# A change to a kernel

A Trainium2 kernel in Tile. Each change is traced through the code before it is run; then its result is given, and at the end why.

## The inputs

From the reference program:

~~~python
D_MODEL = 1024
BATCH = 1
SEQ = 256
DEPTH = 2
HEAD_DIM = 64
A_HEADS = 4
A_CONFIGS = ((128, 1), (512, 4), (2048, 16))
B_HEADS = 4
B_KV_HEADS = 2
B_WINDOW = 128
ROPE_THETA = 150000.0
C_HEADS = 8
C_KV_HEADS = 2
CMP_BLOCK = 32
CMP_STRIDE = 16
CMP_HIDDEN = 256
SEL_BLOCK = 64
SEL_TOPK = 16
C_WINDOW = 512
BLOCK = 128
REL_BUCKETS = 32
REL_MAX_DIST = 2048
D_FF = 4 * D_MODEL
MIX_WIDTH = (A_HEADS + B_HEADS + C_HEADS) * HEAD_DIM
DN_ALPHA = (2 * DEPTH) ** 0.25
DN_BETA = (8 * DEPTH) ** -0.25
LN_EPS = 1e-5
NEG = -1e30
FORCE = 1e4
IN_WIDTHS = (
    A_HEADS * HEAD_DIM, A_HEADS * HEAD_DIM, A_HEADS * HEAD_DIM,
    B_HEADS * HEAD_DIM, B_KV_HEADS * HEAD_DIM, B_KV_HEADS * HEAD_DIM,
    C_HEADS * HEAD_DIM,
    C_KV_HEADS * HEAD_DIM, C_KV_HEADS * HEAD_DIM,
    C_KV_HEADS * HEAD_DIM, C_KV_HEADS * HEAD_DIM,
    C_KV_HEADS * HEAD_DIM, C_KV_HEADS * HEAD_DIM,
    C_HEADS * 3,
)
N_IN = sum(IN_WIDTHS)
_drawn_inputs = setup_inputs
def setup_inputs(seed: int = 0) -> dict:
    key = jax.random.key(seed)
    ks = jax.random.split(key, 16)
    f32 = jnp.float32
    nrm = lambda k, shape, s: jax.random.normal(k, shape, f32) * s
    return {
        "x": nrm(ks[0], (BATCH, SEQ, D_MODEL), 1.0),
        "c": nrm(ks[1], (BATCH, D_MODEL), 1.0),
        "positions": jnp.broadcast_to(jnp.arange(SEQ, dtype=jnp.int32), (BATCH, SEQ)),
        "w_in": nrm(ks[2], (DEPTH, D_MODEL, N_IN), D_MODEL ** -0.5),
        "w_out": nrm(ks[3], (DEPTH, MIX_WIDTH, D_MODEL), DN_BETA * MIX_WIDTH ** -0.5),
        "rel_bias": nrm(ks[4], (REL_BUCKETS, A_HEADS + C_HEADS), 0.2),
        "sinks": nrm(ks[5], (DEPTH, B_HEADS), 1.0),
        "cmp_pos": nrm(ks[6], (DEPTH, 2, CMP_BLOCK, HEAD_DIM), 0.1),
        "cmp_w1": nrm(ks[7], (DEPTH, 2, CMP_BLOCK * HEAD_DIM, CMP_HIDDEN), (CMP_BLOCK * HEAD_DIM) ** -0.5),
        "cmp_w2": nrm(ks[8], (DEPTH, 2, CMP_HIDDEN, HEAD_DIM), CMP_HIDDEN ** -0.5),
        "mlp_w1": nrm(ks[9], (DEPTH, D_MODEL, D_FF), D_MODEL ** -0.5),
        "mlp_w2": nrm(ks[10], (DEPTH, D_FF, D_MODEL), DN_BETA * D_FF ** -0.5),
        "ada_w": nrm(ks[11], (DEPTH, D_MODEL, 6 * D_MODEL), 0.1 * D_MODEL ** -0.5),
        "ada_b": nrm(ks[12], (DEPTH, 6 * D_MODEL), 0.01),
        "ln_g": 1.0 + nrm(ks[13], (DEPTH, 2, D_MODEL), 0.02),
        "ln_b": nrm(ks[14], (DEPTH, 2, D_MODEL), 0.02),
    }
def setup_inputs(seed=0):
    import zlib
    import numpy as np
    out = dict(_drawn_inputs(seed))
    spreads = {}
    factors = {'rel_bias': 4.184, 'sinks': 8.0, 'cmp_pos': 5.082, 'ada_b': 4.644}
    for name, (base, spread) in spreads.items():
        noise = np.random.default_rng([zlib.crc32(name.encode()), seed]).standard_normal(out[name].shape)
        drawn = base * np.exp(spread * noise) if base else spread * noise
        out[name] = __import__('jax').numpy.asarray(drawn.astype(out[name].dtype))
    for name, factor in factors.items():
        out[name] = (out[name] * factor).astype(out[name].dtype)
    return out
~~~

## The kernel

This version passes the check below.

~~~python
import math
from contextlib import ExitStack
import numpy as np
import concourse.bass as bass
import concourse.tile as tile
from concourse import mybir
from concourse._compat import with_exitstack
F32 = mybir.dt.float32
F32R = mybir.dt.float32r
I32 = mybir.dt.int32
AF = mybir.ActivationFunctionType
OP = mybir.AluOpType
AX = mybir.AxisListType
PSUM = bass.MemoryType.PSUM
DRAM = bass.MemoryType.DRAM
S, D, DEPTH, FF, N_IN = 256, 1024, 2, 4096, 2584
KC = D // 128
NCMP = 15
BIG = 1e30
LN_EPS = 1e-5
RT2 = math.sqrt(2.0)
GELU_C = math.sqrt(2.0 / math.pi)
NTOE = 384
_c = lambda o, n=64: list(range(o, o + n))
T_TILES = (
    [_c(1792, 128), _c(1920, 128), _c(2048, 128), _c(2304, 128)]
    + [_c(1280 + 64 * g) + _c(1280 + 64 * (g + 4)) for g in range(4)]
    + [_c(768 + 64 * t) + _c(768 + 64 * (t + 2)) for t in range(2)]
    + [_c(1024, 128), _c(0, 128), _c(128, 128), _c(256, 128), _c(384, 128)]
)
VC_COLS = _c(2176, 128) + _c(2432, 128) + _c(2560, 24)
VAB_COLS = _c(512, 256) + _c(1152, 128)
NVC, NVAB = len(VC_COLS), len(VAB_COLS)
_FIRST = [c for t in T_TILES[:10] for c in t] + VC_COLS
NFIRST = len(_FIRST)
_LATE = [("t10", 0, 8, T_TILES[10]), ("vab0", 0, 4, VAB_COLS), ("vab1", 4, 4, VAB_COLS),
         ("t11", 0, 8, T_TILES[11] + T_TILES[12]), ("t13", 0, 8, T_TILES[13] + T_TILES[14])]
CHUNKS = [[(f"k{k}", k, 1, _FIRST) for k in range(KC)] + _LATE,
          [("vc0", 0, 4, VC_COLS), ("vc1", 4, 4, VC_COLS)]
          + [(f"t{t}", 0, 8, T_TILES[t] + T_TILES[t + 1]) for t in (0, 2, 4, 6, 8)] + _LATE]
CHUNK_OFF = [{}, {}]
for _l in range(DEPTH):
    _o = 0
    for _n, _k0, _nk, _cols in CHUNKS[_l]:
        CHUNK_OFF[_l][_n] = (_o, _nk, len(_cols))
        _o += 128 * _nk * len(_cols)
W_IN_SIZE = _o
MIX_ROWS = ([r for g in range(4) for r in _c(512 + 64 * g) + _c(512 + 64 * (g + 4))]
            + [r for t in range(2) for r in _c(256 + 64 * t) + _c(256 + 64 * (t + 2))]
            + _c(0, 256))
ADA = {1: (1024, 1536, 0, 512), 2: (4096, 4608, 3072, 3584)}
GATE = {3: 2048, 4: 5120}
def _consts():
    i = np.arange(128)
    ident = np.eye(128, dtype=np.float32)
    swap64 = np.zeros((128, 128), np.float32)
    swap64[(i + 64) % 128, i] = 1.0
    swap32 = np.zeros((128, 128), np.float32)
    swap32[i ^ 32, i] = 1.0
    dist = 128 + i[:, None] - np.arange(256)[None, :]
    maskb = np.where((dist >= 0) & (dist <= 127), 0.0, BIG).astype(np.float32)
    q = np.arange(256).reshape(2, 128).T
    valid = (16 * np.arange(16)[None, None, :] + 31 <= q[:, :, None]) & (np.arange(16) < NCMP)
    cmask = np.where(valid, 0.0, BIG).astype(np.float32).reshape(128, 32)
    cval = valid.astype(np.float32).reshape(128, 32)
    half = 32
    freq = (np.float32(150000.0) ** (-np.arange(half, dtype=np.float32) / half)).astype(np.float32)
    frq = freq[i % 32][:, None]
    sgn = np.where(i % 64 < 32, -1.0, 1.0).astype(np.float32)[:, None]
    mhalf = np.full((128, 1), -0.5, np.float32)
    sel = (i[:, None] % 32 == np.arange(32)[None, :]).astype(np.float32)
    vmask = (i[:, None] // 16 == np.arange(8)[None, :]).astype(np.float32)
    return np.concatenate([ident, swap64, swap32, maskb, cmask, cval, frq, sgn, mhalf, sel, vmask], axis=1)
def _onehot():
    d = (NTOE - 1 - 127) - np.arange(NTOE) + 0
    d = 255 - np.arange(NTOE)
    dd = np.maximum(d, 1).astype(np.float32)
    large = 16 + (np.log(dd / 16) / math.log(2048 / 16) * 16).astype(np.int32)
    b = np.where(d < 16, np.maximum(d, 0), np.minimum(large, 31))
    out = np.zeros((33, 2, NTOE), np.float32)
    ok = d >= 0
    for g in range(2):
        out[b[ok], g, np.nonzero(ok)[0]] = -1.0
        out[32, g, ~ok] = BIG
    cnt = ((d <= 128).astype(np.float32) + (d % 4 == 0) + (d % 16 == 0)).astype(np.float32)
    a = np.where(cnt > 0, -np.log(np.maximum(cnt, 1)), BIG)
    out[32, 0] = np.where(ok, a, BIG)
    return out
CO = dict(ident=0, swap64=128, swap32=256, maskb=384, cmask=640, cval=672, frq=704, sgn=705, mhalf=706, sel=707, vmask=739)
NCO = 747
P1 = dict(c=0, ab0=8, sel2=24)
NP1 = 26
P2 = dict(ab=0, ln=48, pos=96, w2=160, sink=672)
NP2 = 680
@with_exitstack
def trunk_kernel(ctx: ExitStack, tc: tile.TileContext, a):
    nc = tc.nc
    pool = lambda name, bufs=1, **k: ctx.enter_context(tc.tile_pool(name=name, bufs=bufs, **k))
    cst = pool("cst")
    big = pool("big")
    raw = pool("raw", 4)
    spl = pool("spl", 4)
    att = pool("att")
    wk = pool("wk", 3)
    sm = pool("sm", 3)
    ps = pool("ps", 2, space=PSUM)
    dr = pool("dr", space=DRAM)
    p1 = cst.tile([128, NP1], F32, name="p1")
    nc.sync.dma_start(p1, a["p1"])
    def rawload(src, n=2048):
        t = raw.tile([128, 2048], F32, name="raw", tag="raw")
        nc.sync.dma_start(t[:, :n], src)
        return t
    def flat(src, off, n):
        return bass.AP(tensor=src.tensor, offset=src.offset + off, ap=[[n, 128], [1, n]])
    co = cst.tile([128, NCO], F32, name="co")
    ident = co[:, 0:128]
    sw64, sw32 = co[:, 128:256], co[:, 256:384]
    cc = lambda k, n: co[:, CO[k]:CO[k] + n]
    p2 = cst.tile([128, NP2], F32, name="p2")
    pp = lambda k, o, n: p2[:, P2[k] + o:P2[k] + o + n]
    se = cst.tile([128, 3, KC], F32, name="se")
    cT = p1[:, 0:KC]
    nc.scalar.activation(se[:, 0], cT, AF.Exp, scale=-1.0)
    nc.vector.tensor_scalar(se[:, 0], se[:, 0], 1.0, None, op0=OP.add)
    nc.vector.reciprocal(se[:, 1], se[:, 0])
    nc.vector.tensor_tensor(se[:, 2], cT, se[:, 1], op=OP.mult)
    silu = se[:, 2]
    crep = cst.tile([128, KC, 32], F32, name="crep")
    nc.vector.tensor_copy(crep, se[:, 2][:, :, None].to_broadcast([128, KC, 32]))
    hT = big.tile([128, 2, KC, S], F32R, name="hT")
    ones = cst.tile([128, 32], F32, name="ones")
    nc.vector.memset(ones, 1.0)
    ROUND = {}
    def gemv_mm(gv, t, kc, j, cols, width, start, stop):
        nc.tensor.matmul(gv[32 * j:32 * j + 32, :width], crep[:, kc, :], t[:, cols:cols + width],
                         start=start, stop=stop, tile_position=(0, 32 * j), skip_group_check=True)
    def parts(t, n):
        hi = spl.tile([128, 1024], F32R, name="whi")[:, :n]
        lo = spl.tile([128, 1024], F32R, name="wlo")[:, :n]
        nc.scalar.activation(hi, t, AF.Copy)
        nc.vector.tensor_tensor(lo, t, hi.bitcast(F32), op=OP.subtract)
        return hi, lo
    def split(t, rows, n):
        out = []
        for i in range(0, rows, 1024 // n):
            step = min(1024 // n, rows - i)
            hi, lo = parts(t[:, i * n:(i + step) * n], step * n)
            out += [(hi[:, k * n:(k + 1) * n], lo[:, k * n:(k + 1) * n]) for k in range(step)]
        return out
    def gemv(l, r, dve=False):
        gate = r in GATE
        w = 256 if gate else 512
        nk = 2 if gate else 1
        if dve:
            acc = [att.tile([128, D], F32, name="qk", tag="qk", bufs=3) for _ in range(1 if gate else 2)]
        else:
            gv = ps.tile([128, 512], F32, name="gv", tag="gv", bufs=1)
        for st in range(KC // nk):
            t = rawload(a["adag"][l, r - 3, st] if gate else a["ada"][l, r - 1, st])
            for k in range(nk):
                kc = st * nk + k
                if dve:
                    for i, ac in enumerate(acc):
                        src = t[:, (k + i) * D:(k + i + 1) * D]
                        if kc == 0:
                            nc.vector.tensor_scalar(ac, src, silu[:, kc:kc + 1], None, op0=OP.mult)
                        else:
                            nc.vector.scalar_tensor_tensor(ac, src, silu[:, kc:kc + 1], ac, op0=OP.mult, op1=OP.add)
                    continue
                for j in range(4):
                    gemv_mm(gv, t, kc, j, (k * 4 + j) * w, w, kc == 0, kc == KC - 1)
            yield
        if dve:
            gv = ps.tile([128, 512], F32, name="gv", tag="gv", bufs=1)
            for j in range(4):
                nc.tensor.matmul(gv[32 * j:32 * j + 32, :w], ones,
                                 acc[j * w // D][:, j * w % D:j * w % D + w], start=True, stop=True,
                                 tile_position=(0, 32 * j), skip_group_check=True)
        rs = wk.tile([128, 512], F32, name="rs", tag="tmp")
        nc.scalar.activation(rs[:, :w], gv[:, :w], AF.Copy)
        if gate:
            abg = wk.tile([128, 512], F32, name="abg", tag="tmp")[:, :256]
            g0 = a["abg"]
            nc.sync.dma_start(abg, bass.AP(tensor=g0.tensor, offset=g0.offset + (l * 2 + r - 3) * D,
                                           ap=[[256, 4], [0, 32], [1, 256]]))
            nc.vector.scalar_tensor_tensor(rs[:, :256], rs[:, :256], 1.0, abg, op0=OP.add, op1=OP.add)
            gd = dr.tile([4, 256], F32, name=f"gd{l}{r}")
            nc.sync.dma_start(gd, rs[0:128:32, :256])
            G = big.tile([128, D], F32, name=f"G{r}")
            nc.sync.dma_start(G, bass.AP(tensor=gd.tensor, offset=gd.offset, ap=[[0, 128], [1, D]]))
            ROUND[l, r] = G
            return
        tp = ps.tile([128, 4, 128], F32, name="tp", tag="pt", bufs=1)
        for i in range(4):
            nc.tensor.transpose(tp[:, i, :], rs[:, i * 128:(i + 1) * 128], ident)
        md = sm.tile([128, 4, 4], F32, name="md")
        ab = {(0, 2): 0, (1, 1): 1, (1, 2): 2}[l, r]
        nc.vector.tensor_tensor(md, tp[:, :, 0:128:32],
                                pp("ab", 16 * ab, 16).rearrange("p (i j) -> p i j", i=4), op=OP.add)
        sb = sm.tile([128, 2, 4, 2], F32, name="sb", bufs=3)
        gam = pp("ln", 16 * ab, 8).rearrange("p (i j) -> p i j", i=4)
        bet = pp("ln", 16 * ab + 8, 8).rearrange("p (i j) -> p i j", i=4)
        nc.vector.scalar_tensor_tensor(sb[:, 0], md[:, :, 0:2], 1.0, gam, op0=OP.add, op1=OP.mult)
        nc.vector.scalar_tensor_tensor(sb[:, 1], md[:, :, 0:2], 1.0, bet, op0=OP.add, op1=OP.mult)
        nc.vector.tensor_tensor(sb[:, 1], sb[:, 1], md[:, :, 2:4], op=OP.add)
        ROUND[l, r] = sb
    fill = []
    def filler(k):
        for _ in range(k):
            while fill:
                try:
                    next(fill[0])
                    break
                except StopIteration:
                    fill.pop(0)
    def first_h(kc):
        gv = ps.tile([128, 512], F32, name="gv", tag="gv", bufs=1)
        t = rawload(a["ada0"][kc])
        for k in range(KC):
            for s in range(2):
                j = 2 * (k % 2) + s
                gemv_mm(gv, t, k, j, (k * 2 + s) * 128, 128, k < 2, k >= KC - 2)
        rs = wk.tile([128, 512], F32, name="rs", tag="tmp")
        nc.scalar.activation(rs[:, :128], gv[:, :128], AF.Copy)
        nc.tensor.matmul(gv[:, 256:258], rs[:, :128], p1[:, 24:26], start=True, stop=True)
        md = sm.tile([128, 2], F32, name="md0")
        nc.vector.scalar_tensor_tensor(md[:, 0:1], gv[:, 256:257], 1.0, p1[:, 8 + 2 * kc:9 + 2 * kc],
                                       op0=OP.add, op1=OP.add)
        nc.vector.tensor_tensor(md[:, 1:2], gv[:, 257:258], p1[:, 9 + 2 * kc:10 + 2 * kc], op=OP.add)
        if kc % 2 == 0:
            nc.sync.dma_start(xT[:, kc:kc + 2], a["xT"][:, kc:kc + 2])
        h32 = wk.tile([128, 512], F32, name="h32", tag="tmp")[:, :S]
        nc.vector.tensor_scalar(h32, xT[:, kc], md[:, 0:1], md[:, 1:2], op0=OP.mult, op1=OP.add)
        nc.scalar.activation(hT[:, 0, kc], h32, AF.Copy)
        nc.vector.tensor_tensor(hT[:, 1, kc], h32, hT[:, 0, kc].bitcast(F32), op=OP.subtract)
    def first_chunk(kc, prs, vs):
        off, _, n = CHUNK_OFF[0][f"k{kc}"]
        t = rawload(flat(a["w_in"][0], off, n), n)
        ws = [parts(t[:, :768], 768), parts(t[:, 768:n], n - 768)]
        for pr, o in enumerate(prs):
            hi, lo = ws[pr // 3]
            for i in range(2):
                c = slice((2 * pr % 6 + i) * 128, (2 * pr % 6 + i + 1) * 128)
                nc.tensor.matmul(o[:, i], hi[:, c], hT[:, 0, kc], start=kc == 0 and i == 0, stop=False,
                                 skip_group_check=True)
                nc.tensor.matmul(o[:, i], hi[:, c], hT[:, 1, kc], start=False, stop=False, skip_group_check=True)
                nc.tensor.matmul(o[:, i], lo[:, c], hT[:, 0, kc], start=False, stop=kc == KC - 1,
                                 skip_group_check=True)
        hi, lo = (w[:, 512:] for w in ws[1])
        for b, o in enumerate(vs):
            v_mm(o, b, kc, hi, lo)
    def wchunk(l, name):
        off, nk, n = CHUNK_OFF[l][name]
        t = rawload(flat(a["w_in"][l], off, nk * n), nk * n)
        return split(t, nk, n)
    def t_pair(w, n=2):
        o = ps.tile([128, n, S], F32, name="mm", tag="mm")
        for i in range(n):
            c = slice(i * 128, (i + 1) * 128)
            for kc in range(KC):
                hi, lo = w[kc]
                nc.tensor.matmul(o[:, i], hi[:, c], hT[:, 0, kc], start=kc == 0, stop=False, skip_group_check=True)
                nc.tensor.matmul(o[:, i], hi[:, c], hT[:, 1, kc], start=False, stop=False, skip_group_check=True)
                nc.tensor.matmul(o[:, i], lo[:, c], hT[:, 0, kc], start=False, stop=kc == KC - 1,
                                 skip_group_check=True)
        return o
    def v_mm(o, b, kc, hi, lo):
        t = slice(b * 128, (b + 1) * 128)
        nc.tensor.matmul(o, hT[:, 0, kc, t], hi, start=kc == 0, stop=False)
        nc.tensor.matmul(o, hT[:, 0, kc, t], lo, start=False, stop=False)
        nc.tensor.matmul(o, hT[:, 1, kc, t], hi, start=False, stop=kc == KC - 1)
    def v_tile(ws, b, n):
        o = ps.tile([128, n], F32, name="mmv", tag="mm")
        for kc in range(KC):
            v_mm(o, b, kc, *ws[kc])
        return o
    def normalise(b, halves, G, lnb, last):
        r = wk.tile([128, D], F32, name="r", bufs=2)
        st = sm.tile([128, 2, 6], F32, name="st")
        for h in range(2):
            s = slice(h * 512, (h + 1) * 512)
            tmp = wk.tile([128, 512], F32, name="tmp", tag="tmp")
            nc.vector.tensor_tensor(tmp, halves[h], G[:, s], op=OP.mult)
            nc.vector.scalar_tensor_tensor(r[:, s], x[:, b, s], RT2, tmp, op0=OP.mult, op1=OP.add)
            nc.vector.bn_stats(st[:, h], r[:, s])
        mv = sm.tile([128, 2], F32, name="mv")
        nc.vector.bn_aggr(mv, st)
        ve = sm.tile([128, 2], F32, name="ve")
        nc.vector.tensor_scalar(ve[:, 0:1], mv[:, 1:2], LN_EPS, None, op0=OP.add)
        nc.gpsimd.tensor_tensor(ve[:, 1:2], ve[:, 0:1], cc("mhalf", 1), op=OP.pow)
        nc.vector.tensor_scalar(r[:, :512], r[:, :512], mv[:, 0:1], ve[:, 1:2], op0=OP.subtract, op1=OP.mult)
        nc.vector.scalar_tensor_tensor(ve[:, 0:1], mv[:, 0:1], -1.0, ve[:, 1:2], op0=OP.mult, op1=OP.mult)
        nc.scalar.activation(r[:, 512:], r[:, 512:], AF.Identity, bias=ve[:, 0:1], scale=ve[:, 1:2])
        eng = nc.vector if last else nc.gpsimd
        for h in range(2):
            s = slice(h * 512, (h + 1) * 512)
            eng.tensor_tensor(x[:, b, s], r[:, s], lnb[:, 0, s], op=OP.mult)
            eng.tensor_tensor(x[:, b, s], x[:, b, s], lnb[:, 1, s], op=OP.add)
            if last:
                nc.sync.dma_start(a["out"][0, b * 128:(b + 1) * 128, s], x[:, b, s])
        return r
    def load_ln(l, s):
        t = big.tile([128, 2, D], F32, name="lnb", bufs=1)
        for i, k in enumerate(("ln_g", "ln_b")):
            src = a[k]
            nc.sync.dma_start(t[:, i], bass.AP(tensor=src.tensor, offset=src.offset + (2 * l + s) * D,
                                               ap=[[0, 128], [1, D]]))
        return t
    def make_h(b, r, sb):
        t = slice(b * 128, (b + 1) * 128)
        for jj in range(2):
            tp = ps.tile([128, 4, 128], F32, name="tp", tag="pt", bufs=1)
            for i in range(4):
                nc.tensor.transpose(tp[:, i, :], r[:, (jj * 4 + i) * 128:(jj * 4 + i + 1) * 128], ident)
            h32 = wk.tile([128, 512], F32, name="h32", tag="tmp")
            h3 = h32.rearrange("p (k t) -> p k t", k=4)
            for i in range(4):
                s_, b_ = sb[:, 0, i, jj:jj + 1], sb[:, 1, i, jj:jj + 1]
                if i % 2:
                    nc.scalar.activation(h3[:, i], tp[:, i], AF.Identity, bias=b_, scale=s_)
                else:
                    nc.vector.tensor_scalar(h3[:, i], tp[:, i], s_, b_, op0=OP.mult, op1=OP.add)
            ks = slice(jj * 4, jj * 4 + 4)
            nc.scalar.activation(hT[:, 0, ks, t], h3, AF.Copy)
            nc.vector.tensor_tensor(hT[:, 1, ks, t], h3, hT[:, 0, ks, t].bitcast(F32), op=OP.subtract)
    bias = cst.tile([128, 12, 256], F32, name="bias")
    cosT = cst.tile([128, S], F32, name="cosT")
    sinT = cst.tile([128, S], F32, name="sinT")
    flip = cst.tile([128, 128], F32, name="flip")
    def bias_rows():
        one = raw.tile([128, 2048], F32, name="raw", tag="raw")
        oh = one[:33, :2 * NTOE].rearrange("p (g n) -> p g n", g=2)
        nc.sync.dma_start(oh, a["oh"])
        nc.sync.dma_start(flip, a["flip"])
        rb = cst.tile([33, 12], F32, name="rb")
        nc.vector.memset(rb, 1.0)
        nc.sync.dma_start(rb[0:32, :], a["rel_bias"])
        out = []
        for g, (h0, n) in enumerate(((0, 4), (4, 8))):
            o = ps.tile([128, 512], F32, name="bt", tag="gv", bufs=1)
            nc.tensor.matmul(o[:n, :NTOE], rb[:, h0:h0 + n], oh[:, g, :], start=True, stop=True)
            v = wk.tile([128, 512], F32, name="bv", tag="tmp")[:8, :NTOE]
            nc.vector.tensor_copy(v[:n], o[:n, :NTOE])
            d = dr.tile([8, NTOE], F32, name=f"bd{g}")
            nc.sync.dma_start(d[:n], v[:n])
            out.append(d)
        return out
    def bias_tables(bd):
        for g, h0, n in ((1, 4, 4), (1, 8, 4), (0, 0, 4)):
            d = bd[g]
            t = new_P().rearrange("p h k -> p (h k)")
            nc.sync.dma_start(t.rearrange("p (h k) -> p h k", h=n),
                              bass.AP(tensor=d.tensor, offset=d.offset + (4 * NTOE if h0 == 8 else 0),
                                      ap=[[1, 128], [NTOE, n], [1, 256]]))
            for i in range(0, n, 2):
                o = ps.tile([128, 512], F32, name="bt", tag="gv", bufs=1)
                nc.tensor.matmul(o, flip, t[:, i * 256:(i + 2) * 256], start=True, stop=True)
                nc.vector.tensor_copy(bias[:, h0 + i:h0 + i + 2, :].rearrange("p h k -> p (h k)"), o)
                yield
    def rope_tables():
        pi32 = att.tile([128, S], I32, name="pi32", tag="pTc", bufs=2)
        src = a["positions"]
        nc.sync.dma_start(pi32, bass.AP(tensor=src.tensor, offset=src.offset, ap=[[0, 128], [1, S]]))
        t = new_P()
        an, k, f = t[:, 0], t[:, 1], t[:, 2]
        nc.vector.tensor_copy(an, pi32)
        nc.vector.tensor_scalar(an, an, cc("frq", 1), None, op0=OP.mult)
        magic = 1.5 * 2 ** 23
        nc.vector.tensor_scalar(k, an, 1.0 / (2 * math.pi), magic, op0=OP.mult, op1=OP.add)
        nc.vector.tensor_scalar(k, k, magic, None, op0=OP.subtract)
        c1 = 6.28125
        c2 = float(np.round((2 * math.pi - c1) * 2 ** 20) / 2 ** 20)
        c3 = 2 * math.pi - c1 - c2
        for c in (c1, c2, c3):
            nc.vector.scalar_tensor_tensor(an, k, -c, an, op0=OP.mult, op1=OP.add)
        nc.vector.scalar_tensor_tensor(f, an, -1.0, an, op0=OP.mult, op1=OP.max)
        nc.vector.tensor_scalar(f, f, -1.0, math.pi / 2, op0=OP.mult, op1=OP.add)
        nc.scalar.activation(cosT, f, AF.Sin)
        nc.vector.tensor_scalar(k, an, -1.0, math.pi, op0=OP.mult, op1=OP.add)
        nc.vector.tensor_tensor(f, an, k, op=OP.min)
        nc.vector.tensor_scalar(k, an, -1.0, -math.pi, op0=OP.mult, op1=OP.add)
        nc.vector.tensor_tensor(f, f, k, op=OP.max)
        nc.scalar.activation(sinT, f, AF.Sin)
        nc.vector.tensor_scalar(sinT, sinT, cc("sgn", 1), None, op0=OP.mult)
    def softmax_head(s, P, mask, init, negm, den):
        nc.vector.tensor_tensor_reduce(out=P, in0=s, in1=mask, scale=1.0, scalar=init,
                                       op0=OP.add, op1=OP.min, accum_out=negm)
        nc.scalar.activation(P, P, AF.Exp, bias=negm, scale=-1.0, accum_out=den)
    def scale_P(act, P, by):
        if act:
            nc.scalar.activation(P, P, AF.Copy, scale=by)
        else:
            nc.vector.tensor_scalar(P, P, by, None, op0=OP.mult)
    def transposed(P, kb):
        tp = ps.tile([128, 4, 128], F32, name="tp", tag="pt", bufs=1)
        for g in range(4):
            nc.tensor.transpose(tp[:, g, :], P[:, g, kb * 128:(kb + 1) * 128], ident)
        pT = att.tile([128, 512], F32, name="pT", bufs=3)
        nc.scalar.activation(pT, tp.rearrange("p g q -> p (g q)"), AF.Copy)
        return pT
    def new_P():
        return att.tile([128, 4, S], F32, name="P", bufs=3)
    def mixed(MX, chunk, n, src, cnt):
        for i in range(0, cnt, 2):
            m = MX[(chunk + i) // 2]
            hi = m[:, 0, :, n * 128:(n + 1) * 128]
            lo = m[:, 1, :, n * 128:(n + 1) * 128]
            s3 = src[:, i:i + 2]
            nc.scalar.activation(hi, s3, AF.Copy)
            nc.vector.tensor_tensor(lo, s3, hi.bitcast(F32), op=OP.subtract)
    def attn_c(n, qC, KK, KCT, vtok, vcr, gt, MX):
        nk = 128 * (n + 1)
        qs = slice(n * 128, (n + 1) * 128)
        sc = ps.tile([128, 4, 2, 16], F32, name="sc", tag="sc")
        for g in range(4):
            nc.tensor.matmul(sc[:, g], qC[g][:, qs], KCT, start=True, stop=True)
        t = att.tile([128, 8, 16], F32, name="cs")
        bc = lambda v: v[:, None, :].to_broadcast([128, 8, NCMP])
        rc = lambda v: v[:, :, None].to_broadcast([128, 8, NCMP])
        mrow = cc("cmask", 32)[:, n * 16:n * 16 + NCMP]
        vrow = cc("cval", 32)[:, n * 16:n * 16 + NCMP]
        ct = t[:, :, :NCMP]
        sx = sm.tile([128, 3, 8], F32, name="sx")
        nc.vector.tensor_tensor(ct, sc.rearrange("p g k c -> p (g k) c")[:, :, :NCMP], bc(mrow), op=OP.add)
        nc.vector.tensor_reduce(sx[:, 0], ct, axis=AX.X, op=OP.min)
        nc.vector.tensor_tensor(ct, ct, rc(sx[:, 0]), op=OP.subtract)
        nc.scalar.activation(ct, ct, AF.Exp, scale=-1.0)
        nc.vector.tensor_tensor(ct, ct, bc(vrow), op=OP.mult)
        nc.vector.tensor_reduce(sx[:, 1], ct, axis=AX.X, op=OP.add)
        nc.vector.tensor_scalar(sx[:, 1], sx[:, 1], 1e-30, None, op0=OP.max)
        nc.vector.reciprocal(sx[:, 2], sx[:, 1])
        nc.vector.tensor_tensor(sx[:, 2].rearrange("p (g k) -> p g k", k=2),
                                sx[:, 2].rearrange("p (g k) -> p g k", k=2),
                                gt[:, n, 0:24:3].rearrange("p (k g) -> p g k", k=2), op=OP.mult)
        nc.vector.tensor_tensor(PC[:, :, :NCMP], ct, rc(sx[:, 2]), op=OP.mult)
        acc = ps.tile([128, 4, 128], F32, name="acc", tag="acc")
        accf = acc.rearrange("p g q -> p (g q)")
        for kv in range(2):
            hs = slice(64 * kv, 64 * kv + 64)
            P = [new_P(), new_P()]
            sx = sm.tile([128, 3, 2, 4], F32, name="sxt")
            for g in range(4):
                s = ps.tile([128, 2, nk], F32, name="s", tag="sc")
                nc.tensor.matmul(s, qC[g][hs, qs], KK[hs, :, :nk], start=True, stop=True)
                for br in range(2):
                    softmax_head(s[:, br], P[br][:, g, :nk], bias[:, 4 + 4 * kv + g, 256 - nk:], BIG,
                                 sx[:, 0, br, g:g + 1], sx[:, 1, br, g:g + 1])
            nc.vector.reciprocal(sx[:, 2], sx[:, 1])
            for br in range(2):
                nc.vector.tensor_tensor(sx[:, 2, br], sx[:, 2, br],
                                        gt[:, n, 12 * kv + 1 + br:12 * kv + 12:3], op=OP.mult)
                for g in range(4):
                    scale_P(br, P[br][:, g, :nk], sx[:, 2, br, g:g + 1])
                for kb in range(n + 1):
                    pT = transposed(P[br], kb)
                    nc.tensor.matmul(accf[hs], vtok[:, kb, 128 * br + 64 * kv:128 * br + 64 * kv + 64], pT,
                                     start=br == 0 and kb == 0, stop=False, skip_group_check=True)
        tp = ps.tile([128, 4, 128], F32, name="tp", tag="pt", bufs=1)
        nc.tensor.transpose(tp[:, 0, :], PC.rearrange("p h c -> p (h c)"), ident)
        pTc = att.tile([128, 256], F32, name="pTc", tag="pTc", bufs=2)
        pTc = pTc[:, :128]
        nc.scalar.activation(pTc, tp[:, 0, :], AF.Copy)
        for g in range(4):
            nc.tensor.matmul(acc[:, g, :], vcr[:, g].rearrange("p k d -> p (k d)"), pTc, start=False, stop=g == 3,
                             skip_group_check=True)
        mixed(MX, 0, n, acc, 4)
    def attn_ab(n, which, q_of, k_of, vcols, vtok, MX, l):
        nk = 128 * (n + 1)
        qs = slice(n * 128, (n + 1) * 128)
        P = new_P()
        sx = sm.tile([128, 4, 4], F32, name="sxt2")
        for pr in range(2):
            s = ps.tile([128, 2, nk], F32, name="s", tag="sc")
            hs = (2 * pr, 2 * pr + 1) if which == "b" else (pr, pr + 2)
            for e, h in enumerate(hs):
                nc.tensor.matmul(s[:, e], q_of(h)[:, qs], k_of(h)[:, :nk], start=True, stop=True)
            for e, h in enumerate(hs):
                if which == "a":
                    m, init = bias[:, h, 256 - nk:], BIG
                else:
                    m, init = cc("maskb", 256)[:, 256 - nk:], nsink[l][:, h:h + 1]
                softmax_head(s[:, e], P[:, h, :nk], m, init, sx[:, 0, h:h + 1], sx[:, 1, h:h + 1])
        if which == "b":
            nc.vector.tensor_tensor(sx[:, 3], sx[:, 0], pp("sink", 4 * l, 4), op=OP.add)
            nc.scalar.activation(sx[:, 3], sx[:, 3], AF.Exp)
            nc.vector.tensor_tensor(sx[:, 1], sx[:, 1], sx[:, 3], op=OP.add)
        nc.vector.reciprocal(sx[:, 2], sx[:, 1])
        for h in range(4):
            scale_P(h % 2, P[:, h, :nk], sx[:, 2, h:h + 1])
        pTs = [transposed(P, kb) for kb in range(n + 1)]
        acc = ps.tile([128, 2, 128], F32, name="acc2", tag="acc")
        if which == "b":
            for kb in range(n + 1):
                for kv in range(2):
                    nc.tensor.matmul(acc.rearrange("p g q -> p (g q)")[64 * kv:64 * kv + 64],
                                     vtok[:, kb, vcols + 64 * kv:vcols + 64 * kv + 64],
                                     pTs[kb][:, 256 * kv:256 * kv + 256], start=kb == 0, stop=kb == n,
                                     skip_group_check=True)
            mixed(MX, 4, n, acc, 2)
        else:
            for pr in range(2):
                for e in range(2):
                    h = 2 * pr + e
                    for kb in range(n + 1):
                        nc.tensor.matmul(acc[64 * e:64 * e + 64, pr, :],
                                         vtok[:, kb, vcols + 64 * h:vcols + 64 * h + 64],
                                         pTs[kb][:, 128 * h:128 * h + 128], start=kb == 0, stop=kb == n,
                                         skip_group_check=True)
            mixed(MX, 6, n, acc, 2)
    PC = cst.tile([128, 8, 16], F32, name="PC")
    nc.vector.memset(PC, 0.0)
    KCT = cst.tile([128, 2, 16], F32, name="KCT")
    nc.vector.memset(KCT, 0.0)
    nsink = [cst.tile([128, 4], F32, name=f"nsink{l}") for l in range(DEPTH)]
    def compress(l, ct):
        Fs = new_P().rearrange("p g k -> p (g k)").rearrange("p (i c a b) -> p i c a b", i=2, c=16, a=2)
        nc.vector.memset(Fs.rearrange("p i c a b -> p (i c a) b")[:, :, NCMP:], 0.0)
        v = att.tile([128, 4, 32], F32, name="u", bufs=1)
        for i in range(2):
            sw = ps.tile([128, S], F32, name="sw", tag="pt", bufs=1)
            nc.tensor.matmul(sw, sw64, ct[:, i], start=True, stop=True)
            F = Fs[:, i]
            pos = pp("pos", (2 * l + i) * 16, 16)
            for kv in range(2):
                for par in range(2):
                    hs = slice(64 * par, 64 * par + 64)
                    src = (ct[:, i] if kv == par else sw)[hs]
                    view = bass.AP(tensor=src.tensor, offset=src.offset + par,
                                ap=[src.ap[0], [2, 16], [16, NCMP]])
                    nc.vector.tensor_tensor(F[hs, :, kv, :NCMP], view, pos[hs, :, None].to_broadcast([64, 16, NCMP]),
                                            op=OP.add)
            o = ps.tile([128, S], F32, name="cp", tag="acc")
            for half in range(2):
                t = rawload(a["cmp_w1"][l, i, half])
                for c in range(8):
                    ch = half * 8 + c
                    j = ch % 4
                    nc.tensor.matmul(o[32 * j:32 * j + 32], F[:, ch].rearrange("p a b -> p (a b)"), t[:, c * 256:(c + 1) * 256],
                                     start=ch < 4, stop=ch >= 12, skip_group_check=True, tile_position=(0, 32 * j))
            pt = att.tile([128, S], F32, name="cpt", bufs=1)
            nc.scalar.activation(pt, o, AF.Copy)
            hid = ps.tile([128, 2, 32], F32, name="hid", tag="sc")
            for half in range(2):
                nc.tensor.matmul(hid[:, half], pt[:, half * 128:(half + 1) * 128], cc("sel", 32),
                                 start=True, stop=True)
            nc.vector.tensor_copy(v[:, 2 * i:2 * i + 2], hid)
        w = att.tile([128, 4, 32], F32, name="uw", bufs=1)
        nc.vector.tensor_tensor(w, v, v, op=OP.mult)
        nc.vector.tensor_scalar(w, w, 0.044715, 1.0, op0=OP.mult, op1=OP.add)
        nc.vector.tensor_tensor(w, w, v, op=OP.mult)
        nc.scalar.activation(w, w, AF.Tanh, scale=GELU_C)
        gK = att.tile([128, 2, 32], F32, name="gK", bufs=1)
        nc.vector.scalar_tensor_tensor(gK, w[:, 0:2], 1.0, v[:, 0:2], op0=OP.add, op1=OP.mult)
        gV = att.tile([128, 2, 4, 32], F32, name="gV", bufs=1)
        for half in range(2):
            rep = lambda z: z[:, 2 + half, None, :].to_broadcast([128, 4, 32])
            nc.vector.scalar_tensor_tensor(gV[:, half], rep(w), 1.0, rep(v), op0=OP.add, op1=OP.mult)
        w2 = pp("w2", l * 256, 256).rearrange("p (i h n) -> p i h n", i=2, h=2)
        o = ps.tile([128, 64], F32, name="cv", tag="sc")
        for kv in range(2):
            hs = slice(64 * kv, 64 * kv + 64)
            for half in range(2):
                nc.tensor.matmul(o[hs, :16], w2[:, 0, half], gK[:, half, 16 * kv:16 * kv + 16],
                                 start=half == 0, stop=half == 1, skip_group_check=True)
        for kv in range(2):
            hs = slice(64 * kv, 64 * kv + 64)
            nc.vector.tensor_scalar(KCT[hs, kv, :NCMP], o[hs, :NCMP], 0.5, None, op0=OP.mult)
        o = ps.tile([128, 64], F32, name="cv2", tag="sc")
        for half in range(2):
            nc.tensor.matmul(o, gV[:, half].rearrange("p g c -> p (g c)"), w2[:, 1, half],
                             start=half == 0, stop=half == 1)
        vcr = att.tile([128, 4, 2, 64], F32, name="vcr", bufs=1)
        nc.vector.scalar_tensor_tensor(vcr.rearrange("p g k d -> p (g k) d"), o[:, None, :].to_broadcast([128, 8, 64]),
                                       0.5, cc("vmask", 8)[:, :, None].to_broadcast([128, 8, 64]),
                                       op0=OP.mult, op1=OP.mult)
        return vcr
    def rope(o, n, scale):
        t = att.tile([128, 2, S], F32, name="ct", tag="ct")[:, :n]
        nc.scalar.activation(t, o, AF.Copy, scale=scale)
        r = att.tile([128, n, S], F32, name=f"rp{n}")
        for i in range(n):
            sw = ps.tile([128, S], F32, name="sw", tag="pt", bufs=1)
            nc.tensor.matmul(sw, sw32, t[:, i], start=True, stop=True)
            nc.vector.tensor_tensor(r[:, i], sw, sinT, op=OP.mult)
            nc.vector.tensor_tensor(t[:, i], t[:, i], cosT, op=OP.mult)
            nc.vector.tensor_tensor(r[:, i], r[:, i], t[:, i], op=OP.add)
        return r
    def qk():
        return att.tile([128, 4, S], F32, name="qk", tag="qk", bufs=3)
    QS = -0.125
    xT = big.tile([128, KC, S], F32, name="x", tag="x")
    prs = [ps.tile([128, 2, S], F32, name="mm", tag=t, bufs=1 if t == "pt" else None)
           for t in ("pt", "sc", "sc", "mm", "mm")]
    vs = [ps.tile([128, NVC], F32, name="mmv", tag="acc") for _ in range(2)]
    btab = iter(())
    for kc in range(KC + 1):
        if kc < KC:
            first_h(kc)
        if kc:
            first_chunk(kc - 1, prs, vs)
        if kc == 2:
            nc.sync.dma_start(co, a["co"])
        if kc == 3:
            bd = bias_rows()
        if kc == 4:
            nc.sync.dma_start(p2, a["p2"])
            btab = bias_tables(bd)
        next(btab, None)
    for _ in btab:
        pass
    for l in range(DEPTH):
        nc.vector.tensor_scalar(nsink[l], pp("sink", 4 * l, 4), -1.0, None, op0=OP.mult)
    fill += [gemv(0, 3), gemv(0, 2)]
    x = None
    for l in range(DEPTH):
        vc = att.tile([128, 2, 256], F32, name="vc")
        gt = att.tile([128, 2, 24], F32, name="gt")
        def vc_out(b, o):
            nc.scalar.activation(vc[:, b], o[:, :256], AF.Copy)
            nc.scalar.activation(gt[:, b], o[:, 256:], AF.Exp, scale=-1.0)
        ct = att.tile([128, 2, S], F32, name="ct", tag="ct")
        KK = att.tile([128, 2, S], F32, name="KK")
        qC = qk()
        if l == 0:
            nc.scalar.activation(ct, prs[0], AF.Copy)
            nc.scalar.activation(KK, prs[1], AF.Copy)
            nc.scalar.activation(qC[:, 0:2], prs[2], AF.Copy, scale=QS)
            nc.scalar.activation(qC[:, 2:4], prs[3], AF.Copy, scale=QS)
            for b in range(2):
                vc_out(b, vs[b])
            rope_tables()
            vcr = compress(l, ct)
            bq = rope(prs[4], 2, QS)
        else:
            make_h(0, rr[0], ROUND[l, 1])
            ws = wchunk(l, "vc0") + wchunk(l, "vc1")
            vc_out(0, v_tile(ws, 0, NVC))
            normalise_b1()
            make_h(1, rr[1], ROUND[l, 1])
            vc_out(1, v_tile(ws, 1, NVC))
            nc.scalar.activation(ct, t_pair(wchunk(l, "t0")), AF.Copy)
            nc.scalar.activation(KK, t_pair(wchunk(l, "t2")), AF.Copy)
            vcr = compress(l, ct)
            for i in range(2):
                nc.scalar.activation(qC[:, 2 * i:2 * i + 2], t_pair(wchunk(l, f"t{4 + 2 * i}")), AF.Copy, scale=QS)
        nc.vector.tensor_scalar(gt, gt, 1.0, None, op0=OP.add)
        nc.vector.reciprocal(gt, gt)
        MX = [att.tile([128, 2, 2, S], F32R, name="mx", bufs=4) for _ in range(4)]
        qCs = [qC[:, g] for g in range(4)]
        attn_c(0, qCs, KK, KCT, vc, vcr, gt, MX)
        attn_c(1, qCs, KK, KCT, vc, vcr, gt, MX)
        if l:
            bq = rope(t_pair(wchunk(l, "t8")), 2, QS)
        bk = rope(t_pair(wchunk(l, "t10"), 1), 1, 1.0)[:, 0]
        filler(2)
        ws = wchunk(l, "vab0") + wchunk(l, "vab1")
        vab = att.tile([128, 2, NVAB], F32, name="vab")
        for b in range(2):
            nc.scalar.activation(vab[:, b], v_tile(ws, b, NVAB), AF.Copy)
        filler(2)
        qa = qk()
        nc.scalar.activation(qa[:, 0:2], t_pair(wchunk(l, "t11")), AF.Copy, scale=QS)
        nc.scalar.activation(qa[:, 2:4], t_pair(wchunk(l, "t13")), AF.Copy)
        for n in range(2):
            attn_ab(n, "b", lambda h: bq[64 * (h // 2):64 * (h // 2) + 64, h % 2],
                    lambda h: bk[64 * (h // 2):64 * (h // 2) + 64], 256, vab, MX, l)
            filler(2)
        for n in range(2):
            attn_ab(n, "a", lambda h: qa[64 * (h % 2):64 * (h % 2) + 64, h // 2],
                    lambda h: qa[64 * (h % 2):64 * (h % 2) + 64, 2 + h // 2], 0, vab, MX, l)
            filler(2)
        if l == 0:
            x = big.tile([128, 2, D], F32, name="x", tag="x")
            nc.sync.dma_start(x, a["x"])
        filler(100)
        lnb = load_ln(l, 0)
        accs = [[ps.tile([128, 512], F32, name="wo", tag=t) for _ in range(2)] for t in ("mm", "sc")]
        WO = []
        def wo(b, c2):
            for k in range(2):
                c = 2 * c2 + k
                hi, lo = WO[c]
                mh, ml = MX[c2][:, 0, k, b * 128:(b + 1) * 128], MX[c2][:, 1, k, b * 128:(b + 1) * 128]
                for h in range(2):
                    s = slice(h * 512, h * 512 + 512)
                    o = accs[b][h]
                    nc.tensor.matmul(o, mh, hi[:, s], start=c == 0, stop=False)
                    nc.tensor.matmul(o, mh, lo[:, s], start=False, stop=False)
                    nc.tensor.matmul(o, ml, hi[:, s], start=False, stop=c == 7)
        for c2 in range(2):
            WO.extend(split(rawload(a["w_out"][l, c2]), 2, 1024))
            for b in range(2):
                wo(b, c2)
        for c2 in range(2, 4):
            WO.extend(split(rawload(a["w_out"][l, c2]), 2, 1024))
        for c2 in range(2, 4):
            wo(0, c2)
        rr = [normalise(0, accs[0], ROUND[l, 3], lnb, False), None]
        fill.append(gemv(l, 4))
        filler(100)
        for c2 in range(2, 4):
            wo(1, c2)
        make_h(0, rr[0], ROUND[l, 2])
        rr[1] = normalise(1, accs[1], ROUND[l, 3], lnb, False)
        NG = FF // 256
        W1, W2, FT = {}, {}, {}
        def load_w1(g):
            W1[g] = split(rawload(a["mlp_w1"][l, g]), 8, 256)
        def new_f():
            return att.tile([128, 2, 2, S], F32R, name="mx", bufs=4)
        def m1_rows(g, b):
            if b == 0:
                load_w1(g)
                FT[g] = new_f()
            o = ps.tile([128, 256], F32, name="mmv", tag="mm")
            for kc in range(KC):
                v_mm(o, b, kc, *W1[g][kc])
            t = wk.tile([128, 512], F32, name="fr", tag="tmp")
            nc.scalar.activation(t[:, :256], o, AF.Relu)
            nc.scalar.activation(t[:, 256:], t[:, :256], AF.Square)
            tp = ps.tile([128, 4, 128], F32, name="tp", tag="gv", bufs=1)
            for i in range(2):
                nc.tensor.transpose(tp[:, i], t[:, 256 + i * 128:384 + i * 128], ident)
            ts = slice(b * 128, (b + 1) * 128)
            nc.scalar.activation(FT[g][:, 0, :, ts], tp[:, :2], AF.Copy)
            nc.vector.tensor_tensor(FT[g][:, 1, :, ts], tp[:, :2], FT[g][:, 0, :, ts].bitcast(F32), op=OP.subtract)
        def m1(g):
            load_w1(g)
            f = FT[g] = new_f()
            o = t_pair(W1[g])
            rs = new_P().rearrange("p (a k) t -> p a k t", a=2)
            nc.scalar.activation(rs[:, 0], o, AF.Relu)
            nc.scalar.activation(rs[:, 1], rs[:, 0], AF.Square)
            nc.scalar.activation(f[:, 0], rs[:, 1], AF.Copy)
            nc.vector.tensor_tensor(f[:, 1], rs[:, 1], f[:, 0].bitcast(F32), op=OP.subtract)
        def m2(g, b):
            if g not in W2:
                W2[g] = split(rawload(a["mlp_w2"][l, g]), 2, 1024)
            f = FT[g]
            t = slice(b * 128, (b + 1) * 128)
            for h in range(2):
                o = accs[b][h]
                s = slice(h * 512, h * 512 + 512)
                for i in range(2):
                    hi, lo = W2[g][i]
                    first, lastk = g == 0 and i == 0, g == NG - 1 and i == 1
                    nc.tensor.matmul(o, f[:, 0, i, t], hi[:, s], start=first, stop=False)
                    nc.tensor.matmul(o, f[:, 0, i, t], lo[:, s], start=False, stop=False)
                    nc.tensor.matmul(o, f[:, 1, i, t], hi[:, s], start=False, stop=lastk)
        EARLY = 2
        for g in range(EARLY):
            m1_rows(g, 0)
        if l == 0:
            fill.append(gemv(1, 1, True))
        make_h(1, rr[1], ROUND[l, 2])
        for g in range(EARLY):
            m1_rows(g, 1)
        lnb = load_ln(l, 1)
        accs = [[ps.tile([128, 512], F32, name="m2", tag=t) for _ in range(2)] for t in ("acc", "sc")]
        for g in range(NG - 2):
            if g + 2 < NG:
                m1(g + 2)
            m2(g, 0)
            m2(g, 1)
            filler(1)
        filler(100)
        last = l == DEPTH - 1
        for g in (NG - 2, NG - 1):
            m2(g, 0)
        rr = [normalise(0, accs[0], ROUND[l, 4], lnb, last), None]
        if not last:
            fill += [gemv(1, 3), gemv(1, 2)]
            filler(6)
        for g in (NG - 2, NG - 1):
            m2(g, 1)
        def normalise_b1(accs=accs, lnb=lnb, l=l, last=last):
            rr[1] = normalise(1, accs[1], ROUND[l, 4], lnb, last)
        if last:
            normalise_b1()
def _layout(i):
    np32 = lambda v: np.ascontiguousarray(v)
    x, c = np.asarray(i["x"])[0], np.asarray(i["c"])[0]
    w_in, w_out = np.asarray(i["w_in"]), np.asarray(i["w_out"])
    ada_w, ada_b = np.asarray(i["ada_w"]), np.asarray(i["ada_b"])
    ln_g, ln_b = np.asarray(i["ln_g"]), np.asarray(i["ln_b"])
    o = {}
    o["xT"] = x.T.reshape(KC, 128, S).transpose(1, 0, 2).copy()
    o["x"] = x.reshape(2, 128, D).transpose(1, 0, 2)
    o["positions"] = np.asarray(i["positions"]).reshape(1, S)
    o["co"], o["oh"], o["flip"] = _consts(), _onehot(), np.eye(128, dtype=np.float32)[::-1]
    o["rel_bias"] = np.asarray(i["rel_bias"])
    parts = []
    for l in range(DEPTH):
        for _, k0, nk, cols in CHUNKS[l]:
            w = w_in[l][k0 * 128:(k0 + nk) * 128][:, cols]
            parts.append(w.reshape(nk, 128, len(cols)).transpose(1, 0, 2).ravel())
    o["w_in"] = np.concatenate(parts).reshape(DEPTH, W_IN_SIZE)
    o["w_out"] = w_out[:, MIX_ROWS].reshape(DEPTH, 4, 2, 128, D).transpose(0, 1, 3, 2, 4).reshape(DEPTH, 4, 128, 2 * D)
    w1 = np.asarray(i["mlp_w1"])
    o["mlp_w1"] = w1.reshape(DEPTH, KC, 128, 16, 256).transpose(0, 3, 2, 1, 4).reshape(DEPTH, 16, 128, 2048)
    w2 = np.asarray(i["mlp_w2"])
    o["mlp_w2"] = w2.reshape(DEPTH, 16, 2, 128, D).transpose(0, 1, 3, 2, 4).reshape(DEPTH, 16, 128, 2048)
    o["cmp_w1"] = (np.asarray(i["cmp_w1"]).reshape(DEPTH, 2, 2, 8, 128, 256).transpose(0, 1, 2, 4, 3, 5)
                   .reshape(DEPTH, 2, 2, 128, 2048))
    ada = np.stack([np.stack([np.stack([ada_w[l][:, s:s + 512] for s in ADA[r]], 1) for r in (1, 2)])
                    for l in range(DEPTH)])
    o["ada"] = ada.reshape(DEPTH, 2, KC, 128, 2048)
    gat = np.stack([np.stack([ada_w[l][:, GATE[r]:GATE[r] + D] for r in (3, 4)]) for l in range(DEPTH)])
    o["adag"] = gat.reshape(DEPTH, 2, 4, 2, 128, D).transpose(0, 1, 2, 4, 3, 5).reshape(DEPTH, 2, 4, 128, 2048)
    f0 = np.stack([ada_w[0][:, D:2 * D], ada_w[0][:, :D]], 1).reshape(KC, 128, 2, KC, 128)
    o["ada0"] = f0.transpose(3, 1, 0, 2, 4).reshape(KC, 128, 2048)
    o["abg"] = np.stack([np.stack([ada_b[l][GATE[r]:GATE[r] + D] for r in (3, 4)]) for l in range(DEPTH)])
    ab0 = np.stack([ada_b[0][D:2 * D].reshape(KC, 128), ada_b[0][:D].reshape(KC, 128)], 1)
    i_ = np.arange(128)[:, None]
    sel2 = ((i_ % 32 == 0) & (i_ // 32 % 2 == np.arange(2)[None, :])).astype(np.float32)
    p1 = [c.reshape(KC, 128).T, ab0.reshape(16, 128).T, sel2]
    o["p1"] = np.concatenate(p1, 1)
    p2 = []
    for l, r in ((0, 2), (1, 1), (1, 2)):
        v = np.stack([ada_b[l][s:s + 512].reshape(4, 128) for s in ADA[r]], 1)
        p2.append(v.reshape(16, 128).T)
    for l, s in ((0, 0), (0, 1), (1, 0)):
        for v in (ln_g, ln_b):
            p2.append(v[l, s].reshape(2, 4, 128).transpose(1, 0, 2).reshape(8, 128).T)
    p2.append(np.asarray(i["cmp_pos"]).reshape(DEPTH * 2 * 16, 128).T)
    p2.append(np.asarray(i["cmp_w2"]).reshape(DEPTH, 2, 2, 128, 64).transpose(3, 0, 1, 2, 4).reshape(128, 512))
    p2.append(np.broadcast_to(np.asarray(i["sinks"]).reshape(1, 8), (128, 8)))
    o["p2"] = np.concatenate(p2, 1)
    o["ln_g"], o["ln_b"] = ln_g, ln_b
    return {k: np32(v) for k, v in o.items()}
def kernel(**inputs):
    import concourse.bacc as _bacc
    from concourse.bass_utils import run_bass_kernel_spmd as _run
    nc = _bacc.Bacc("TRN2", target_bir_lowering=False, num_devices=1)
    arrays, args = {}, {}
    for name, v in _layout(inputs).items():
        arrays[f"in_{name}_dram"] = v
        args[name] = nc.dram_tensor(f"in_{name}_dram", v.shape, mybir.dt.from_np(v.dtype), kind="ExternalInput").ap()
    args["out"] = nc.dram_tensor("out_0_dram", (1, S, D), F32, kind="ExternalOutput").ap()
    with tile.TileContext(nc) as tc:
        trunk_kernel(tc, args)
    r = _run(nc, [arrays], core_ids=[0])
    return r.results[0]["out_0_dram"]
~~~

## The check

Each version is built for the chip and then run in the instruction-level simulator with its race detector on. The run must end, and the outputs must be finite and agree with the reference within bounds. A version can fail by a data race, a semaphore race, a deadlock, NaN or inf, wrong values, a read of memory that it has not written, or a refusal by the build. The simulator fills memory that was never written with NaN and refuses most reads of bytes that still belong to an earlier tile. Tile gives a tile its slot at its first write; tiles of one tag take their slots in the order in which the code first writes them, while other ready work may be reordered; a deadlock over slots is found when the kernel is built. The race detector takes semaphore waits and drains, with what follows from them, as order. Queue order serves between TensorE's matmuls and transposes, except in the row-tile case below; on another engine it does not order a compute instruction's write after an earlier compute instruction's read, whatever the distance. It also counts as data races, when nothing orders them, two engines on one PSUM bank and 32-partition quadrant, reads included; two matmuls from different row tiles of one tiling mode into one bank and quadrant; and two Pool instructions in which different Q7 cores both read or both write the same 16 partitions, the cores being counted from each operand's start partition. A wait on an engine's compute instruction covers its earlier compute instructions. Most reads of SBUF or PSUM bytes last written under another tensor's name are refused, padding included.

## Change 1, to the kernel above

~~~diff
--- before.py
+++ after.py
@@ -148,7 +148,7 @@
             hi, lo = parts(t[:, i * n:(i + step) * n], step * n)
             out += [(hi[:, k * n:(k + 1) * n], lo[:, k * n:(k + 1) * n]) for k in range(step)]
         return out
-    def gemv(l, r, dve=False):
+    def gemv(l, r, dve=False, early=0):
         gate = r in GATE
         w = 256 if gate else 512
         nk = 2 if gate else 1
@@ -156,8 +156,13 @@
             acc = [att.tile([128, D], F32, name="qk", tag="qk", bufs=3) for _ in range(1 if gate else 2)]
         else:
             gv = ps.tile([128, 512], F32, name="gv", tag="gv", bufs=1)
+        ahead = []
         for st in range(KC // nk):
-            t = rawload(a["adag"][l, r - 3, st] if gate else a["ada"][l, r - 1, st])
+            load = lambda i: rawload(a["adag"][l, r - 3, i] if gate else a["ada"][l, r - 1, i])
+            if st == 0 and early:
+                ahead += [load(i) for i in range(early)]
+                yield
+            t = ahead[st] if st < len(ahead) else load(st)
             for k in range(nk):
                 kc = st * nk + k
                 if dve:
@@ -633,10 +638,11 @@
             vcr = compress(l, ct)
             bq = rope(prs[4], 2, QS)
         else:
+            normalise_b1()
             make_h(0, rr[0], ROUND[l, 1])
             ws = wchunk(l, "vc0") + wchunk(l, "vc1")
             vc_out(0, v_tile(ws, 0, NVC))
-            normalise_b1()
+            filler(7)
             make_h(1, rr[1], ROUND[l, 1])
             vc_out(1, v_tile(ws, 1, NVC))
             nc.scalar.activation(ct, t_pair(wchunk(l, "t0")), AF.Copy)
@@ -697,12 +703,12 @@
         for c2 in range(2, 4):
             wo(0, c2)
         rr = [normalise(0, accs[0], ROUND[l, 3], lnb, False), None]
-        fill.append(gemv(l, 4))
-        filler(100)
+        fill.append(gemv(l, 4, early=4))
+        filler(1)
         for c2 in range(2, 4):
             wo(1, c2)
+        rr[1] = normalise(1, accs[1], ROUND[l, 3], lnb, False)
         make_h(0, rr[0], ROUND[l, 2])
-        rr[1] = normalise(1, accs[1], ROUND[l, 3], lnb, False)
         NG = FF // 256
         W1, W2, FT = {}, {}, {}
         def load_w1(g):
@@ -751,6 +757,7 @@
         EARLY = 2
         for g in range(EARLY):
             m1_rows(g, 0)
+        filler(100)
         if l == 0:
             fill.append(gemv(1, 1, True))
         make_h(1, rr[1], ROUND[l, 2])
@@ -770,8 +777,8 @@
             m2(g, 0)
         rr = [normalise(0, accs[0], ROUND[l, 4], lnb, last), None]
         if not last:
-            fill += [gemv(1, 3), gemv(1, 2)]
-            filler(6)
+            fill += [gemv(1, 3, early=4), gemv(1, 2)]
+            filler(1)
         for g in (NG - 2, NG - 1):
             m2(g, 1)
         def normalise_b1(accs=accs, lnb=lnb, l=l, last=last):
~~~

### Trace

1. The hunks in the diff's order.
 - `gemv` signature: gains `early=0`.
 - `gemv` body: a list `ahead`. At `st == 0` with `early`, it takes that many `raw` tiles (tag "raw", pool `bufs=4`) and yields before any matmul.
 - Start of layer 1: `normalise_b1()` moves above `make_h(0, ...)`, and `filler(7)` takes its old place. This touches "r", "tmp", `x`, "raw", "gv".
 - After `wo(0, ...)`: `gemv(l, 4, early=4)` with `filler(1)` instead of a full drain.
 - `normalise(1, ...)` moves above `make_h(0, rr[0], ...)`.
 - After the first `m1_rows(g, 0)` loop: a new `filler(100)`.
 - End of layer 0: `gemv(1, 3, early=4)` and `filler(1)` instead of `filler(6)`.

2. Indices of the new load. For r=4, `gate` is true, so `nk = 2` and `KC // nk = 4` stages. `ahead += [load(i) for i in range(early)]` reads `a["adag"][l, 1, 0..3]`, all four valid blocks of 128 x 2048. Then `t = ahead[st] if st < len(ahead) else load(st)` picks `ahead[0..3]`, and no fifth load occurs. The lambda uses its argument `i`, so the loop variable `st` does not disturb it. For r=3 the block index is 0 with the same four stages. The values match the old ones.

3. What has been emitted after `filler(1)` in the middle of layer 0? The earlier `filler(100)` ran until `fill` was empty, so `fill[0]` is the new generator. `next` executes `gv = ps.tile(...)`, which writes nothing and so takes no slot. It then makes four rawloads and stops at the new `yield`. No matmul of this gemv exists yet. Call the four raw tiles A0 to A3.

4. Who frees A0 to A3? Their only readers are `gemv_mm(gv, t, kc, j, ...)`. A tile's release depends on all its accessors. Stage 0 reads A0 with kc 0 and 1, stage 1 reads A1 with kc 2 and 3, stage 3 reads A3 with kc 6 and 7. Every one of these matmuls writes the single tile `gv`, tag "gv", `bufs=1`. They are emitted only at the next filler call, the added `filler(100)` after `for g in range(EARLY): m1_rows(g, 0)`.

5. Does other code in between need a raw slot? `wo(1, c2)` uses `WO[4..7]`, split before the gemv, in `spl` tiles. `normalise` and `make_h` take "r", "tmp", "pt", and no raw. Then `m1_rows(0, 0)` calls `load_w1(0)`, that is `split(rawload(a["mlp_w1"][l, g]), 8, 256)`. This is the fifth raw tile after A0..A3, call it B0. With four slots and raw tiles first written in code order, B0's DMA cannot start until one of A0..A3 is released.

6. Could the scheduler bring the gemv matmuls forward, since they need only `crep` and A0? Ready work may be reordered, so the code position alone does not block them. They need the "gv" slot, however. The tag's first writes follow code order, and `m1_rows` contains `tp = ps.tile([128, 4, 128], F32, name="tp", tag="gv", bufs=1)`. The transposes of `m1_rows(0, 0)` and of `m1_rows(1, 0)` write that tag before the first gemv matmul in code order. The gemv's `gv` must therefore follow both `tp` tiles. Creating `gv` earlier with `ps.tile` does not help, because the slot is given at the first write.

7. Do those `tp` tiles depend on B0? `nc.tensor.transpose(tp[:, i], t[:, 256 + i * 128:384 + i * 128], ident)` reads `t`. That comes from Square of Relu of `o`, and `o` comes from `v_mm(o, b, kc, *W1[g][kc])`, whose operands are the `whi`/`wlo` parts of B0. The ring is as follows.
 - B0's load waits for the release of one of A0..A3.
 - That release waits for gemv matmuls on `gv`.
 - `gv` waits for `tp` of `m1_rows(0, 0)` to be first written and freed.
 - `tp` waits for W1[0], which waits for B0.
 Every link holds whichever of the four A tiles might be freed first, since all of them are read only by matmuls into `gv`. `m1_rows(1, 0)` adds a second copy of the ring through its own load.

8. Did the old order have this ring? There `filler(100)` emitted all gemv matmuls ahead of `m1_rows`. `gv` was first in the tag and its raw tiles freed one by one. The new order of first writes in "gv" is `tp`, `tp`, `gv`, while in "raw" it is A0..A3, B0. The two tags now disagree.

9. The remaining places, first the end of layer 0. `gemv(1, 3, early=4)` again holds four raw slots. `m2(NG-2, 1)` and `m2(NG-1, 1)` use W2 entries already split. In layer 1, `wchunk(l, "vc0")` wants a raw slot before `filler(7)`. No "gv" tile is first written between: `make_h` uses "pt" and `v_tile` uses "mm". The gemv matmuls there can be moved forward, needing only `crep` and the A tiles, so this place has no forced ring.

10. `filler(7)` at layer 1: four steps emit stages 0 to 3 of gemv(1, 3). The next call ends it and starts gemv(1, 2), for three stages in total. The later `filler(2)` calls finish it, and no intermediate "gv" user stands in the attention code. `ROUND[1, 3]` and `ROUND[1, 2]` exist by the drain before `lnb`.

11. Moved normalise calls: `r` has `bufs=2`, and `rr[0]` and `rr[1]` are two tiles, so the second does not need the first freed. `make_h(1, ...)` still follows its normalise in both places. `ROUND[l, 4]` is set by the added `filler(100)`, well before `normalise(0, accs[0], ROUND[l, 4], ...)`. In layer 0, `gemv(1, 1, True)` is appended after the drain, so its order is unchanged. These close.

12. Weighing. The wait ring of steps 5 to 7 is met in layer 0 while slots are handed out, before any simulation, and no legal reordering breaks it. Nothing else found competes with it. The forecast is a deadlock over the "raw" and "gv" slots, found when the kernel is built.

Verdict before the run: it deadlocks (chance of passing: 3 in 100).

### Result

The version deadlocked.

~~~text
DeadlockException: Deadlock detected!
Tile raw_1942 (needed by I-1943, InstDMACopy from kernel.py::112) is waiting for a slot of tag 'raw' (without tag= or offset=, a tile's tag is its name) of pool 'raw' (bufs=4); all of that tag's slots are held by raw_1864, raw_1866, raw_1868, raw_1870.
Tile tp_2083 (needed by I-2084, InstMatmult from kernel.py::320) is waiting for a slot of tag 'pt' of pool 'ps' (bufs=1); all of that tag's slots are held by tp_2071.
Tile lnb_5069 (needed by I-5070, InstDMACopy from kernel.py::312) is waiting for a slot of tag 'lnb' (without tag= or offset=, a tile's tag is its name) of pool 'big' (bufs=1); all of that tag's slots are held by lnb_2161.
If the tiles on a line above must be live at the same time, raise bufs= for their tag or give some of them another tag.
  line 848, in kernel: with tile.TileContext(nc) as tc:
~~~

## Trying a fix

Steps 5 to 8 found this ring: raw_1942 is B0, and raw_1864, raw_1866, raw_1868 and raw_1870 are A0 to A3. The tp_2083 and lnb_5069 lines name later work stalled behind it. The repair is to let gemv's "gv" tile be written before W1[0] exists.

~~~diff
--- before.py
+++ after.py
@@ -726,5 +726,5 @@
             nc.scalar.activation(t[:, :256], o, AF.Relu)
             nc.scalar.activation(t[:, 256:], t[:, :256], AF.Square)
-            tp = ps.tile([128, 4, 128], F32, name="tp", tag="gv", bufs=1)
+            tp = ps.tile([128, 4, 128], F32, name="tp", tag="pt", bufs=1)
             for i in range(2):
                 nc.tensor.transpose(tp[:, i], t[:, 256 + i * 128:384 + i * 128], ident)
~~~

With m1_rows on "pt", the gemv tile comes next in "gv", so its matmuls can run as soon as A0 to A3 land and release them for B0. In "pt" the code order is make_h(0), two m1_rows tiles, make_h(1), two more m1_rows tiles, none needing a later one. PSUM stays at eight banks. The remaining risk is a hidden ring at the layer boundary, where the same forward move of gemv(1, 3) must happen; step 9 finds nothing against it. Chance of passing: 88 in 100.

The patched version passed the check.

The pass confirms that taking the `m1_rows` transposes off "gv" removes the ring, and that the layer boundary hides no second one; the patched version was not run on a chip. The patch cures the fault and keeps every line of the change. It gives up an overlap: those transposes now share the one "pt" slot with `make_h`. Moving the added `filler(100)` above the first `m1_rows` loop is another place, untested.

## Why change 1 failed

The deciding rule is that a tag's tiles are first written in code order and a slot passes on only when its holder is released. It comes from Tile's slot allocation, so a matmul whose operands are ready still waits while an earlier tile of its tag is unwritten. Before the change, `filler(100)` traced the whole gemv ahead of `m1_rows`, so "raw" and "gv" agreed in order.

On a chip. The build stops while the instructions are being ordered, so no program exists and nothing reaches a chip.

The trace in hindsight. Steps 5 to 7 decided it and hold: a fifth `raw` tile with four held, and the "gv" order that stops the gemv matmuls from moving forward. Step 8 correctly names the opposed orders of the two tags. The message shows the four holders and the waiting fifth; the "gv" link, which its lines leave out, is borne out by the one-line repair that moves only `tp`.

To carry over. When a change fills all the slots of one tag ahead and defers the readers that free them, list each tag whose slots those readers need, and check that no tile earlier in such a tag's code order needs a further slot of the filled tag before it can be written or released.
